# Two-layer modulated transformer trunk with dense feed-forward and top-two expert routing

A Trainium2 kernel in Tile, and a series of changes to it. Each change is traced through the code, then its result is given.

The kernel runs two mixer layers, a dense feed-forward and a layer of eight experts over 256 tokens, with TensorE accumulating in PSUM banks drawn by tag and VectorE and ScalarE draining them. In `moe`, each expert gathers its tokens through a one-hot matrix, goes through `up`, `mid` and `down` in four column groups, and is added back to `acc` by `scatter`. Weights stream on the SP queue into `ring`, 14 buffers borrowed from pools that earlier phases have left; the first loads are issued before a runtime branch and listed in `loaded`, and both branches read them. The branch on expert 0's token count runs expert 0 as `Large` or `Small`, and a later loop handles tokens beyond an expert's capacity. Semaphores come from the framework's tracking of tile accesses, and a tile's slot is released after the last instruction that accesses it.

## The kernel

This version passes the check below. Parts that the changes do not touch are left out, as marked.

~~~python
import math
from contextlib import ExitStack
import numpy as np
import concourse.bass as bass
import concourse.tile as tile
from concourse import mybir
F32 = mybir.dt.float32
F32R = mybir.dt.float32r
I32 = mybir.dt.int32
AF = mybir.ActivationFunctionType
OP = mybir.AluOpType
AX = mybir.AxisListType
P = 128
D = 1024
KT = 8
RAWS = 4
SPL = 3
SPLM = 1
RAWM = 2
QTAG = (("pj", "dn", "ns"), ("dn", "ns", "pj"))
NPE = (4, 4, 0, 2)
S = 256
NT = 2
PIN = 5416
FF = 3584
NE = 8
EPS = 1e-6
NEG = -1e30
MAGIC = 1597463007.0
BIGR = 12582912.0
O_Z, O_B, O_MG = 1536, 2048, 3368
NSA_W = O_MG - O_B
C_B, C_A, C_Q, C_CK, C_CV, C_SK, C_SV, C_WK, C_WV, C_NG = 0, 8, 16, 528, 656, 784, 912, 1040, 1168, 1296
# ... lines 34 to 73 left out
_, COFF = const_table()
NCONST = sum(n for _, n in COFF.values())
def trunk(ctx, tc, A, out, dbg=None, stop=None):
    nc = tc.nc
    dbg = dbg or (lambda name, ap: None)
    pool = lambda name, bufs=1, **k: ctx.enter_context(tc.tile_pool(name=name, bufs=bufs, **k))
# ... lines 80 to 84 left out
    BIG = ("L0", "L0b", "L1", "qk", "ge", "mg0")
    NSA = ("mt", "UU", "taba", "tabb", "tabca", "tabcb", "kT", "zb", "kd", "pr", "pT")
    cur = {}
    def bank(tag, name="ps"):
        if tag == "mi":
            seq["mi"] = seq.get("mi", -1) + 1
            tag = ("no", "pj", "pj")[seq["mi"] % 3]
        return cur["psum"].tile([P, 512], F32, tag=tag, name=name, bufs=cur["bufs"][tag])
    def psum_pool(name, **bufs):
        assert sum(bufs.values()) == 8
        es_ = ExitStack()
        cur["psum"] = es_.enter_context(tc.tile_pool(name=name, bufs=1, space=bass.MemoryType.PSUM))
        cur["bufs"] = bufs
        return es_
    mm = nc.tensor.matmul
    V, SC, G = nc.vector, nc.scalar, nc.gpsimd
    ct = cst.tile([P, NCONST], F32, name="ct")
    NC0 = 2 * P + 64
    nc.scalar.dma_start(ct[:, 0:NC0], A["consts"][:, 0:NC0])
    C = {k: ct[:, o:o + n] for k, (o, n) in COFF.items()}
    ident = C["ident"]
    ones = C["ones"]
    def tr(out_, in_, k=P):
        return nc.tensor.transpose(out_, in_, ident[:k, :k])
    def bc(ap, shape):
        return ap.to_broadcast(shape)
    def rsq(src, n, scale, name, post):
        ha = cst.tile([P, n], F32, tag=f"rsq_a{n}", name=name + "a", bufs=2)
        y = cst.tile([P, n], F32, tag=f"rsq_y{n}", name=name + "y", bufs=2)
        u = cst.tile([P, n], F32, tag=f"rsq_u{n}", name=name + "u", bufs=2)
# ... lines 115 to 130 left out
    ini = es0.enter_context(tc.tile_pool(name="init", bufs=1))
    r1 = ini.tile([P, P], F32, name="r1")
    r2 = ini.tile([P, P], F32, name="r2")
    r3 = ini.tile([P, P], F32, name="r3")
    rc = ini.tile([8, P], F32, name="rc")
    xtok = ini.tile([P, NT, D], F32, name="xtok")
# ... lines 137 to 143 left out
    posi = cst.tile([P, 3], I32, name="posi")
    vb = cst.tile([P, 2, 272], F32, name="vb")
# ... lines 146 to 149 left out
    cols = cst.tile([P, 3, P], F32, name="cols")
    pt = bank("dn", "pcol")
    cact = cst.tile([P, 8], F32, name="cact")
# ... lines 153 to 163 left out
    xT = cst.tile([P, KT, S], F32, name="xT")
    acc = act.tile([P, NT, D], F32, tag="acc", name="acc")
    wr = cst.tile([P, KT, NE], F32, name="wr")
    def slot_raw(name):
        more = cur.get("raw") or []
        i = seq["load"] = seq.get("load", -1) + 1
        i %= RAWS + len(more)
        if i < RAWS:
            return raws.tile([P, 2048], F32, tag="raw", name=name, bufs=RAWS)
        pl_, tag = more[i - RAWS]
        return pl_.tile([P, 2048], F32, tag=tag, name=name, bufs=1)
    def load(src, k, n, name, per=0):
        per = per or min(k, 2048 // n // 4 * 4)
        rs = []
        for k0 in range(0, k, per):
            r = slot_raw(name)
            m = min(per, k - k0)
            r = r[:, :m * n].rearrange("p (k n) -> p k n", k=m)
            nc.sync.dma_start(r, src[:, k0:k0 + m])
            rs.append(r)
        return lambda k_, n_=None: rs[k_ // per][:, k_ % per] if n_ is None else rs[k_ // per][:, k_ % per:k_ % per + n_]
    seq = {"split": 0}
    def split(src, shape, name):
# ... lines 187 to 193 left out
        hi = pl_.tile([P, 1072], F32R, tag="hi" + tag, name=name + "h", bufs=n)
        lo = pl_.tile([P, 1072], F32R, tag="lo" + tag, name=name + "l", bufs=n)
# ... lines 196 to 204 left out
    def mm3(o, w, x, start, stop):
        mm(o, w[0], x[0], start=start, stop=False, skip_group_check=True)
        mm(o, w[0], x[1], start=False, stop=False, skip_group_check=True)
        mm(o, w[1], x[0], start=False, stop=stop, skip_group_check=True)
    modc = [cst.tile([P, 48], F32, name=f"modc{l}") for l in range(2)]
    pend = []
    def ada(l, o, tag="pj", npe=0, turn=False):
        w = load(A["w_ada"][l][:, o:o + 512].rearrange("(k p) n -> p k n", p=P), KT, 512, f"ada{l}_{o}")
        acc = cur["tmp"].tile([P, 512], F32, tag="adacc", name=f"adacc{l}_{o}", bufs=2)
# ... lines 214 to 223 left out
    def flush():
# ... lines 225 to 231 left out
        if turn:
            red = cst.tile([P, 16], F32, tag="red", name="red", bufs=2)
            for i in range(2):
                tt = cur["tmp"].tile([P, S], F32, tag="ht", name="adat", bufs=3)
# ... lines 236 to 244 left out
    def norm_start(name, tag="dn", gather=False):
        pss = bank(tag, "pss")
        kept = []
        def add(k):
            sq = cur["tmp"].tile([P, S], F32, tag="ht", name=name + "s", bufs=3)
# ... lines 250 to 263 left out
    def norm_scale(sums, name):
        return rsq(sums[:, 0:NT], 2, 1.0 / D, name + "r", None)
    def norm_bc(r, tag="dn"):
        pb = bank(tag, "pb")
        for t in range(NT):
            tr(pb[:, t * P:(t + 1) * P], bc(r[:, t:t + 1], [P, P]))
        return pb
    def norm_mod(l, which, name, pb, part=None):
        sh, sc_ = (0, 8) if which == 0 else (24, 32)
        w = (n_mix if which == 0 else n_ffn)[:, l * 8:l * 8 + 8]
        if not part:
            cur["am"] = cst.tile([P, 8], F32, tag="am", name=name + "am", bufs=2)
            cur["hx"] = (act.tile([P, KT, S], F32R, tag="hh", name=name + "h"),
                         act.tile([P, KT, S], F32R, tag="hl", name=name + "l"))
# ... lines 278 to 283 left out
        for k in (*ks, None):
            if k is not None:
                s_ = modc[l][:, sh + k:sh + k + 1]
                f = cur["tmp"].tile([P, S], F32, tag="ht", name=name + "f", bufs=3)
# ... lines 288 to 293 left out
        return hh, hl
    def chunk_b(raw, x, c0=0, kk=KT, tag="pj", pb=None, ks=None):
        pb = bank(tag, "pj") if pb is None else pb
        for k4 in ks or range(0, kk, 4):
            hi, lo = split(raw(k4, 4)[:, :, c0:c0 + 256], (4, 256), "w")
            for k in range(4):
                for j in range(2):
                    c = slice(j * P, (j + 1) * P)
                    mm3(pb[:, j * S:(j + 1) * S], (hi[:, k, c], lo[:, k, c]), (x[0][:, k4 + k], x[1][:, k4 + k]),
                        start=(k4 + k == 0 and j == 0), stop=k4 + k == kk - 1)
        return pb
    def chunk_t(pb, raw, x, n, ks):
        for k4 in ks:
            hi, lo = split(raw(k4, 4), (4, n), "wn")
            for k in range(4):
                kt = k4 + k
                for t in range(NT):
                    s = slice(t * P, (t + 1) * P)
                    o = pb[t][:, 0:n]
                    mm(o, x[0][:, kt, s], hi[:, k], start=kt == 0, stop=False)
                    mm(o, x[0][:, kt, s], lo[:, k], start=False, stop=False)
                    mm(o, x[1][:, kt, s], hi[:, k], start=False, stop=kt == KT - 1)
    def win_cols(l, c0, n, k0=0):
        f = load(A["w_in"][l][k0 * P:, c0:c0 + n].rearrange("(k p) n -> p k n", p=P), KT - k0, n, f"win{l}_{c0}")
        return lambda k_, n_=None: f(k_ - k0, n_)
    def win_half(l, c0, n):
        return load(A["w_in"][l][0:D // 2, c0:c0 + n].rearrange("(k p) n -> p k n", p=P), 4, n, f"win{l}_{c0}")
    cs = cst.tile([P, 2, 3, 32], F32, name="cs")
# ... lines 322 to 325 left out
    def tables():
        posf = cst.tile([P, 3], F32, name="posf")
        G.tensor_copy(posf, posi)
        at = cur["tmp"].tile([P, 288], F32, tag="ang", name="ang")
# ... lines 330 to 352 left out
    def rope_tabs(l, mp):
        ta = mp.tile([P, NT, 3, 64], F32, tag="taba", name=f"taba{l}")
        tb = mp.tile([P, NT, 3, 64], F32, tag="tabb", name=f"tabb{l}")
        tca = mp.tile([P, 64], F32, tag="tabca", name=f"tabca{l}")
        tcb = mp.tile([P, 64], F32, tag="tabcb", name=f"tabcb{l}")
        def mk(a, b, w, t):
            for h in range(2):
                G.tensor_tensor(a[:, h * 32:h * 32 + 32], w[:, h * 32:h * 32 + 32], cs[:, 0, t], op=OP.mult)
                G.tensor_tensor(b[:, h * 32:h * 32 + 32], w[:, 32 - h * 32:64 - h * 32], cs[:, 1, t], op=OP.mult)
            G.tensor_scalar(b[:, 0:32], b[:, 0:32], -1.0, None, op0=OP.mult)
# ... lines 363 to 367 left out
    def mixer(l, hx, mp, late, begun=()):
        rd = lambda c0, n: win_cols(l, c0, n)
        es_ = ExitStack()
        mq = es_.enter_context(tc.tile_pool(name="nsa", bufs=1, side="right"))
        T = lambda shape, name, bufs=1, tag=None: (
            big if (tag or name) in BIG else mq if (tag or name) in NSA else mp).tile(
# ... lines 374 to 379 left out
        npk = T([P, NT, 536], "npk")
        def proj(dst, c0, n):
            o0 = O_B + c0 + {id(npb): 0, id(npc): C_CK, id(npk): C_SK}[id(dst)]
            half = o0 in begun
            pb = begun[o0] if half else [bank("pj", "pn") for _ in range(NT)]
            with tc.issue_after(cur["normed"]) if half else ExitStack():
                chunk_t(pb, win_cols(l, o0, n, 4 if half else 0), hx, n, (4,) if half else (0, 4))
            for t in range(NT):
                if dst is npc:
                    for d in range(2):
                        SC.activation(dst[:, t, :, d], pb[t][:, 0:n].rearrange("p (a d) -> p a d", a=4), AF.Copy)
                else:
                    SC.activation(dst[:, t, c0:c0 + n], pb[t][:, 0:n], AF.Copy)
        K_SV, K_WK, K_WV, K_NG = C_SV - C_SK, C_WK - C_SK, C_WV - C_SK, C_NG - C_SK
        proj(npb, 0, 264)
        sg = T([P, NT, 32], "sg")
        def sigm(d, src):
            SC.activation(d, src, AF.Exp, scale=-1.0)
            V.tensor_scalar(d, d, 1.0, None, op0=OP.add)
            V.reciprocal(d, d)
# ... lines 400 to 467 left out
        for a8 in range(2):
            w1s = []
            for kv in range(2):
                w1 = cur["tmp"].tile([P, 512], F32, tag="adacc", name=f"wc1{l}{kv}{a8}", bufs=2)
# ... lines 472 to 557 left out
        for s, src in ((1, kf), (0, qf)):
            for b in range(4):
                sq = cur["tmp"].tile([P, S], F32, tag="ht", name="sq", bufs=3)
# ... lines 561 to 577 left out
        X = bv
        kb = T([P, 4, S], "kb")
        masks = mq.tile([P, 2, P], F32R, tag="masks", name=f"masks{l}")
# ... lines 581 to 593 left out
        UU = T([P, 3, 16, 16], "UU")
# ... lines 595 to 597 left out
        LT = lambda t, hs_: L0[hs_.start // 4][:, :, 0, 0:P] if t == 0 else L1[:, hs_, 0]
# ... lines 599 to 690 left out
        W = T([P, 8, 64], "W", tag="cx")
# ... lines 692 to 724 left out
        for b in range(4):
            sq = cur["tmp"].tile([P, S], F32, tag="ht", name="sq", bufs=3)
# ... lines 727 to 827 left out
        bh = mp.tile([P, 4, S], F32R, tag="qT", name=f"obh{l}")
        bl = mp.tile([P, 4, S], F32R, tag="npk", name=f"obl{l}")
# ... lines 830 to 832 left out
        if l:
            early.append(es1.enter_context(tc.tile_pool(name="early", bufs=1, side="right")))
        def gates(half):
            m_ = T([P, KT, S], f"mg{half}", tag="ge" if half else None)
            for c in range(2):
                raw = rd(O_MG + half * D + c * 512, 512)
                for b in range(0, 4, 2):
                    SC.activation(m_[:, c * 4 + b:c * 4 + b + 2], v2(chunk_b(raw, hx, b * P)), AF.Tanh, scale=0.5)
                late(half * 3 + c)
            return m_
        def outproj(w, x, m_, half):
            for c in range(2):
                cw = slice(c * 512, (c + 1) * 512)
# ... lines 846 to 859 left out
        xhl = big.tile([P, 2, 4, S], F32R, tag="qk", name=f"oa{l}")
# ... lines 861 to 873 left out
        yh = act.tile([P, KT, S], F32R, tag="hh", name=f"yh{l}")
        yl = act.tile([P, KT, S], F32R, tag="hl", name=f"yl{l}")
# ... lines 876 to 880 left out
        if l:
# ... lines 882 to 888 left out
            am = cst.tile([P, 8], F32, tag="am", name="am", bufs=2)
# ... lines 890 to 915 left out
        def part(k):
            mm(pl[0:8, 0:S], wam[:, k], xT[:, k], start=k == 0, stop=k == KT - 1, skip_group_check=True)
# ... lines 918 to 938 left out
    def dense(hx, mp):
        py = [bank(t, "py") for t in ("dn", "dn", "dn", "no")]
        v2 = lambda ps_: ps_.rearrange("p (j s) -> p j s", j=2)
        more = [(0, 5120), (0, 5632)] + [(1, 512 * i) for i in range(12)]
        def up(c):
            cw = slice(c * 256, (c + 1) * 256)
            r1_ = load(A["w1_dense"][0][:, cw].rearrange("(k p) n -> p k n", p=P), KT, 256, f"w1_{c}")
            r3_ = load(A["w3_dense"][0][:, cw].rearrange("(k p) n -> p k n", p=P), KT, 256, f"w3_{c}")
            return [chunk_b(r_, hx) for r_ in (r1_, r3_)]
        def mid(pb):
            u = mp.tile([P, 2, S], F32, tag="mt", name="u", bufs=2)
            uh = mp.tile([P, 2, S], F32R, tag="pr", name="uh", bufs=2)
            ul = mp.tile([P, 2, S], F32R, tag="pT", name="ul", bufs=2)
            SC.activation(u, v2(pb[0]), AF.Silu)
            V.tensor_tensor(u, u, v2(pb[1]), op=OP.mult)
            SC.activation(uh, u, AF.Copy)
            V.tensor_tensor(ul, u, uh.bitcast(F32), op=OP.subtract)
            return uh, ul
        def down(c, uh, ul):
            r2_ = load(A["w2_dense"][0][c * 256:c * 256 + 256].rearrange("(j p) n -> p j n", p=P), 2, D, f"w2_{c}", 2)
            for j in range(2):
                hi, lo = split(r2_(j), (D,), "w2")
                for k in range(KT):
                    kc = slice(k * P, k * P + P)
                    mm3(py[k // 2][:, (k % 2) * S:(k % 2) * S + S], (hi[:, kc], lo[:, kc]), (uh[:, j], ul[:, j]),
                        start=(c == 0 and j == 0 and k % 2 == 0), stop=(c == 13 and j == 1))
        last = None
        for c in range(14):
# ... lines 967 to 970 left out
            with tc.issue_after(cur["normed"]):
                ada(*more[c], tag="ns", turn=True)
        down(*last)
        flush()
        add = norm_start("n2", "ns")
        for k in range(KT):
            V.scalar_tensor_tensor(xT[:, k], py[k // 2][:, (k % 2) * S:(k % 2) * S + S], modc[0][:, 40 + k:41 + k],
                                   xT[:, k], op0=OP.mult, op1=OP.add)
            add(k)
        return add
    def moe(mp, lg, rf, px, am, manual):
        T = lambda shape, name, dt=F32, bufs=1, tag=None: mp.tile(shape, dt, tag=tag or name, name=name, bufs=bufs)
        v4 = lambda ps_: ps_.rearrange("p (n i) -> p n i", n=4)
        W1, W3, W2 = (A[n][0] for n in ("w1_moe", "w3_moe", "w2_moe"))
        rank = T([P, NT, 8], "rank")
        sel = T([P, NT, 8], "sel")
        cmp_ = T([P, NT, 8, 8], "cmp", bufs=2, tag="u")
        eq = T([P, NT, 8, 8], "eq", bufs=2, tag="u")
        own, other = bc(lg[:, :, :, None], [P, NT, 8, 8]), bc(lg[:, :, None, :], [P, NT, 8, 8])
        V.tensor_tensor(eq, own, other, op=OP.is_equal)
        V.tensor_tensor(cmp_, own, other, op=OP.is_lt)
        V.tensor_tensor(eq, eq, bc(before[:, None], [P, NT, 8, 8]), op=OP.mult)
        V.tensor_tensor(cmp_, cmp_, eq, op=OP.add)
        V.tensor_reduce(rank, cmp_, axis=AX.X, op=OP.add)
        V.tensor_scalar(sel, rank, 2.0, None, op0=OP.is_lt)
        def one_hot(slot_e, small=False):
            oneh = T([P, NT, P], "oneh")
            for t in range(NT):
                if small:
                    V.tensor_scalar(oneh[:, t].rearrange("p (a i) -> p a i", a=2), bc(C["iota1"][:, None, 0:64], [P, 2, 64]),
                                    slot_e[:, t:t + 1], None, op0=OP.is_equal)
                else:
                    V.tensor_scalar(oneh[:, t], C["iota1"], slot_e[:, t:t + 1], None, op0=OP.is_equal)
            return oneh
        xr = act.tile([P, NT, D], F32, tag="hh", name="xr")
        for q, t, pt_ in px:
            cur["xr"] = SC.activation(xr[:, t, q * 512:q * 512 + 512], pt_, AF.Copy, scale=rf[:, t:t + 1]).ins
        for q, t, pt_ in px:
            SC.activation(acc[:, t, q * 512:q * 512 + 512], pt_, AF.Copy)
        mi = lambda name: bank("pj", name)
        def hidden():
            seq["ph"] = seq.get("ph", -1) + 1
            return bank(("dn", "dn", "dn", "no")[seq["ph"] % 4], "ph")
        pk = mi("pk")
        mm(pk[:, 0:8], C["upi"], sel[:, 0], start=True, stop=True)
        mm(pk[:, 8:16], ones, sel[:, 0], start=True, stop=False)
        mm(pk[:, 8:16], C["upi"], sel[:, 1], start=False, stop=True)
        mm(pk[:, 16:24], ones, sel[:, 0], start=True, stop=False)
        mm(pk[:, 16:24], ones, sel[:, 1], start=False, stop=True)
        cnt0 = T([P, 1], "cnt0", I32)
        V.tensor_copy(cnt0, pk[:, 16:17])
        slot = T([P, NT, 8], "slot")
        V.tensor_tensor(slot, sel, pk[:, 0:16].rearrange("p (t e) -> p t e", t=NT), op=OP.mult)
        def gathered(oneh, q, f):
            pg = mi("pg")
            for j in range(4):
                k = q * 4 + j
                for t in range(NT):
                    mm(pg[:, j * P:(j + 1) * P], xr[:, t, k * P:(k + 1) * P], oneh[:, t], start=t == 0, stop=t == NT - 1)
            for j in range(4):
                k = q * 4 + j
                V.tensor_scalar(f[j], pg[:, j * P:(j + 1) * P], am[:, k:k + 1], modc[1][:, 24 + k:25 + k],
                                op0=OP.mult, op1=OP.add)
        def gather(oneh, done=None):
            gh = T([P, KT, P], "gh", F32R)
            gl = T([P, KT, P], "gl", F32R)
            for q, (k0, n) in enumerate(((0, 4), (4, 4)) if done is None else ((0, 5), (5, 3))):
                ks = slice(k0, k0 + n)
                if done is None:
                    f = T([P, 4, P], "gf", F32, 2, tag="u")
                    gathered(oneh, q, [f[:, j] for j in range(4)])
                else:
                    f = done[q]
                SC.activation(gh[:, ks], f, AF.Copy)
                V.tensor_tensor(gl[:, ks], f, gh[:, ks].bitcast(F32), op=OP.subtract)
            return gh, gl
        def gather_small(oneh):
            g = T([P, KT, 64], "gs", tag="gh")
            pg = mi("pg")
            for k in range(KT):
                for t in range(NT):
                    mm(pg[:, k * 64:(k + 1) * 64], xr[:, t, k * P:(k + 1) * P], oneh[:, t, 0:64], start=t == 0, stop=t == NT - 1)
            for k in range(KT):
                V.tensor_scalar(g[:, k], pg[:, k * 64:(k + 1) * 64], am[:, k:k + 1], modc[1][:, 24 + k:25 + k],
                                op0=OP.mult, op1=OP.add)
            return [g[:, k] for k in range(KT)]
        def turned(oneh, dt=F32R):
            onet = T([P, S], "onet", dt, 2)
            pt_ = mi("pot")
            for t in range(NT):
                tr(pt_[:, t * P:(t + 1) * P], oneh[:, t])
            SC.activation(onet, pt_[:, 0:S], AF.Copy)
            return onet
        GRP = ((0, 1024), (1024, 1024), (2048, 1024), (3072, 512))
        def blocks(w, e, r0, n, c0, width, get):
            i = 0
            while i < n:
                m, r = loaded.pop(0) if loaded else fetch(w, e, r0 + i * P, 2048 // width, c0, width, get)
                for j in range(m):
                    yield r[:, j]
                i += m
        def fetch(w, e, a, per, c0, width, get):
            r = get().rearrange("p (k n) -> p k n", k=per)
            nc.sync.dma_start(r, w[bass.ds(e, 1), a:a + per * P, c0:c0 + width].rearrange("e (k p) n -> p (e k) n", p=P))
            return per, r
        class Large:
            def __init__(self, e, g, get):
                self.e, self.g, self.get, self.u, self.py = e, g, get, {}, None
            def up(self, q):
                c0, width = GRP[q]
                gh, gl = self.g
                self.ph = []
                for w in (W1, W3):
                    pa = [hidden() for _ in range(width // 512)]
                    for k, raw in enumerate(blocks(w, self.e, 0, KT, c0, width, self.get)):
                        cur["lo"] = V
                        hi, lo = split(raw, (width,), "wm")
                        for s_, d_ in ((gh, hi), (gl, hi), (gh, lo)):
                            for i, p_ in enumerate(pa):
                                mm(p_, s_[:, k], d_[:, i * 512:i * 512 + 512], start=k == 0 and d_ is hi and s_ is gh,
                                   stop=k == KT - 1 and d_ is lo)
                    self.ph.append(pa)
            def mid(self, q):
                if q == 0:
                    self.uu = T([P, 2, 8, P], "uu", F32R)
                uh, ul = self.u[q] = self.uu[:, 0], self.uu[:, 1]
                for i, (p1, p3) in enumerate(zip(*self.ph)):
                    u = T([P, 512], "u", F32, 2)
                    SC.activation(u, p1, AF.Silu)
                    V.tensor_tensor(u, u, p3, op=OP.mult)
                    pt_ = mi("put")
                    for j in range(4):
                        tr(pt_[:, j * P:(j + 1) * P], u[:, j * P:(j + 1) * P])
                    b = slice(4 * i, 4 * i + 4)
                    SC.activation(uh[:, b], v4(pt_), AF.Copy)
                    V.tensor_tensor(ul[:, b], v4(pt_), uh[:, b].bitcast(F32), op=OP.subtract)
            def down(self, q):
                c0, width = GRP[q]
                if q == 0:
                    self.py = [bank("ns", "py") for _ in range(2)]
                uh, ul = self.u[q]
                nb = width // P
                for j, raw in enumerate(blocks(W2, self.e, c0, nb, 0, D, self.get)):
                    cur["lo"] = V
                    hi, lo = split(raw, (D,), "w2")
                    for s_, d_ in ((uh, hi), (ul, hi), (uh, lo)):
                        for n, p_ in enumerate(self.py):
                            mm(p_, s_[:, j], d_[:, n * 512:n * 512 + 512], start=q + j == 0 and d_ is hi and s_ is uh,
                               stop=q == 3 and j == nb - 1 and d_ is lo)
            def scatter(self, n, onet, fin):
                y = T([P, 512], "u", F32, 2)
                V.tensor_tensor(y, self.py[n], gfr[n], op=OP.mult)
                yh, yl = T([P, 512], "yh", F32R), T([P, 512], "yl", F32R)
                SC.activation(yh, y, AF.Copy)
                V.tensor_tensor(yl, y, yh.bitcast(F32), op=OP.subtract)
                po = [mi("pso") for t in range(NT)]
                for i, y_ in enumerate((yh, yl)):
                    for t in range(NT):
                        mm(po[t], onet[:, t * P:(t + 1) * P], y_, start=i == 0, stop=i == 1)
                for t in range(NT):
                    fin(t, n, po[t])
        class Small:
            def __init__(self, e, g, get):
                self.e, self.g, self.get, self.u, self.py = e, g, get, {}, None
            def up(self, q):
                c0, width = GRP[q]
                h = width // 2
                self.ph = []
                for w in (W1, W3):
                    p_ = hidden()
                    for k, raw in enumerate(blocks(w, self.e, 0, KT, c0, width, self.get)):
                        for i in range(2):
                            mm(p_[i * 64:i * 64 + 64, 0:h], self.g[k], raw[:, i * h:i * h + h], start=k == 0, stop=k == KT - 1,
                               skip_group_check=True)
                    self.ph.append(p_)
            def mid(self, q):
                h = GRP[q][1] // 2
                nb = h // P
                u = T([P, 512], "u", F32, 2)
                p1, p3 = self.ph
                SC.activation(u[:, 0:h], p1[:, 0:h], AF.Silu)
                V.tensor_tensor(u[:, 0:h], u[:, 0:h], p3[:, 0:h], op=OP.mult)
                pt_ = mi("put")
                for j in range(nb):
                    tr(pt_[:, j * P:(j + 1) * P], u[:, j * P:(j + 1) * P])
                if q == 0:
                    self.uu = T([P, 2, 4, P], "us", tag="uu")
                ut = self.u[q] = self.uu[:, q % 2]
                SC.activation(ut[:, 0:nb], pt_[:, 0:h].rearrange("p (n i) -> p n i", n=nb), AF.Copy)
            def down(self, q):
                c0, width = GRP[q]
                if q == 0:
                    self.py = bank("ns", "py")
                nb = width // P
                for j, raw in enumerate(blocks(W2, self.e, c0, nb, 0, D, self.get)):
                    i, b = divmod(j, nb // 2)
                    for n in range(2):
                        mm(self.py[n * 64:n * 64 + 64], self.u[q][:, b, i * 64:i * 64 + 64], raw[:, n * 512:n * 512 + 512],
                           start=q + j == 0, stop=q == 3 and j == nb - 1, skip_group_check=True)
            def scatter(self, t, onet, fin):
                if t == 0:
                    self.y = T([P, 512], "yh")
                    V.tensor_tensor(self.y, self.py, gf2, op=OP.mult)
                po = [mi("pso") for n in range(2)]
                for n in range(2):
                    r = slice(n * 64, n * 64 + 64)
                    mm(po[n], onet[r, t * P:(t + 1) * P], self.y[r], start=True, stop=True)
                for n in range(2):
                    fin(t, n, po[n])
        gf2 = T([P, 512], "gf2")
        seq["m"] = 0
        cur["spl"] = mp
        ring = ([(big, t, 1) for t in BIG] + [(raws, "raw", RAWS)] * RAWS + [(act, "hl", 1)] + [(early[0], "rawm", RAWM)] * RAWM
                + [(None, xT.rearrange("p k s -> p (k s)"), 1)])
        ring = [tag if pl_ is None else pl_.tile([P, 2048], F32, tag=tag, name=f"m{i}", bufs=n)
                for i, (pl_, tag, n) in enumerate(ring)]
        def tiles():
            i = seq["m"]
            seq["m"] += 1
            return ring[i % len(ring)]
        def add_to(w, done=None):
            def fin(t, n, po):
                d = slice(n * 512, n * 512 + 512)
                V.scalar_tensor_tensor(acc[:, t, d], po, w(t), acc[:, t, d], op0=OP.mult, op1=OP.add)
                if done:
                    done(t, d)
            return fin
        o_ = out.rearrange("o (t p) d -> p (o t) d", p=P)
        def store(t, d):
            (nc.sync if t else nc.scalar).dma_start(o_[:, t, d], acc[:, t, d])
        SMALL = 4
        cnti = T([P, 1], "cnti", I32)
        ordi = T([P, 7], "ordi", I32)
        comb = T([P, NT, 8], "comb")
        late_ = T([P, NT, 8], "late")
        sp = T([P, NT, 7], "sp")
        cp = T([P, NT, 7], "cp")
        cnt = T([P, 8], "cnt")
        oneh = one_hot(slot[:, :, 0])
        g0 = (T([P, 5, P], "g0"), cols)
        g0k = [g0[0][:, k] for k in range(5)] + [g0[1][:, k] for k in range(3)]
        gathered(oneh, 0, g0k[0:4])
        gathered(oneh, 1, g0k[4:8])
        V.tensor_copy(cnt, pk[:, 16:24])
        manual.close()
        loaded = []
        for q in range(2):
            c0, width = GRP[q]
            for w in (W1, W3):
                for i in range(0, KT, 2):
                    if len(loaded) < len(ring):
                        loaded.append(fetch(w, 0, i * P, 2, c0, width, tiles))
        def rest(PLACE):
            r8 = T([P, 8], "r8")
            more, same_ = T([P, 8, 8], "more"), T([P, 8, 8], "same")
            own_, other_ = bc(cnt[:, :, None], [P, 8, 8]), bc(cnt[:, None, :], [P, 8, 8])
            V.tensor_tensor(more, own_, other_, op=OP.is_lt)
            V.tensor_tensor(same_, own_, other_, op=OP.is_equal)
            V.tensor_tensor(same_, same_, before, op=OP.mult)
            V.tensor_tensor(more, more, same_, op=OP.add)
            V.tensor_reduce(r8, more[:, :, 1:8], axis=AX.X, op=OP.add)
            perm = T([P, 7, 7], "perm")
            pe_ = T([P, 7, 7], "pe", tag="same")
            for i, place in enumerate(PLACE):
                V.tensor_scalar(perm[:, i], r8[:, 1:8], float(place), None, op0=OP.is_equal)
            of_ = T([P, 7], "of")
            V.tensor_tensor(pe_, perm, bc(C["iota8"][:, None, 1:8], [P, 7, 7]), op=OP.mult)
            V.tensor_reduce(of_, pe_, axis=AX.X, op=OP.add)
            V.tensor_copy(ordi, of_)
            def sorted_(dst, src):
                for t in range(NT):
                    V.tensor_tensor(pe_, perm, bc(src[:, t, None, 1:8], [P, 7, 7]), op=OP.mult)
                    V.tensor_reduce(dst[:, t], pe_, axis=AX.X, op=OP.add)
            sorted_(sp, slot)
            few = T([P, 8], "few")
            V.tensor_scalar(few, r8, float(SMALL), 64.0, op0=OP.is_ge, op1=OP.mult)
            V.memset(few[:, 0:1], 0.0)
            for t in range(NT):
                V.scalar_tensor_tensor(late_[:, t], slot[:, t], -128.0, few, op0=OP.add, op1=OP.add)
            V.tensor_tensor(cnt, cnt, few, op=OP.add)
            mx_ = T([P, 1], "mx")
            V.tensor_reduce(mx_, cnt, axis=AX.X, op=OP.max)
            V.tensor_copy(cnti, mx_)
            oh = [T([P, NT, 8], f"oh{i}") for i in range(2)]
            m = [T([P, NT], f"m{i}") for i in range(2)]
            wt = T([P, 2, NT], "wt")
            for i in range(2):
                V.tensor_scalar(oh[i], rank, float(i), None, op0=OP.is_equal)
                V.tensor_tensor(comb, lg, oh[i], op=OP.mult)
                V.tensor_reduce(m[i], comb, axis=AX.X, op=OP.add)
            V.tensor_tensor(wt[:, 1], m[1], m[0], op=OP.subtract)
            SC.activation(wt[:, 1], wt[:, 1], AF.Exp)
            V.tensor_scalar(wt[:, 0], wt[:, 1], 1.0, None, op0=OP.add)
            V.reciprocal(wt[:, 0], wt[:, 0])
            V.tensor_tensor(wt[:, 1], wt[:, 1], wt[:, 0], op=OP.mult)
            for i in range(2):
                V.tensor_tensor(oh[i], oh[i], bc(wt[:, i][:, :, None], [P, NT, 8]), op=OP.mult)
            V.tensor_tensor(comb, oh[0], oh[1], op=OP.add)
            dbg("comb", comb)
            sorted_(cp, comb)
            for n in range(2):
                r = slice(n * 64, n * 64 + 64)
                SC.activation(gf2[r], gfr[n][r], AF.Copy)
        weight = lambda i: (lambda t: cp[:, t, i - 1:i] if i else comb[:, t, 0:1])
        def experts(first, PLACE):
            kinds = [first] + [place >= SMALL for place in PLACE]
            if first:
                more = [(spl, t, SPL) for t in ("hi", "lo") * SPL] + [(mp, t, SPLM) for t in ("hi2", "lo2") * SPLM]
                blk = [(w, i * P, GRP[1]) for w in (W1, W3) for i in range(KT)][2 * (len(loaded) - KT):]
                blk += [(W2, i * P, (0, D)) for i in range(KT)]
                for (pl_, tag, n), (w, a, (c0, width)) in zip(more, blk):
                    loaded.append(fetch(w, 0, a, 1, c0, width, lambda: pl_.tile([P, 1072], F32, tag=tag, name="half", bufs=n)[:, 0:1024]))
            oneh = one_hot(slot[:, :, 0], first)
            g = [a[:, 0:64] for a in g0k] if first else gather(oneh, g0)
            prev = None
            for i, small in enumerate(kinds):
                if i == 0:
                    ex = (Small if small else Large)(0, g, tiles)
                else:
                    e = nc.values_load(ordi[0:1, i - 1:i], engines=[mybir.EngineType.SP], min_val=1, max_val=7,
                                       skip_runtime_bounds_check_because="it is the number of one of the experts 1 to 7")
                    ex = (Small if small else Large)(e, g, tiles)
                for q in range(4):
                    ex.up(q)
                    if i + q == 0:
                        onet = turned(oneh, F32 if first else F32R)
                        rest(PLACE)
                    if q == 0:
                        ex.mid(0)
                    if q < 2 and prev:
                        prev.scatter(q, lonet, add_to(weight(i - 1)))
                    if q == 0:
                        continue
                    if q == 3 and i < NE - 1:
                        oneh = one_hot(sp[:, :, i], kinds[i + 1])
                    ex.down(q - 1)
                    ex.mid(q)
                    if q == 3 and i < NE - 1:
                        g = (gather_small if kinds[i + 1] else gather)(oneh)
                        lonet, onet = onet, turned(oneh, F32 if kinds[i + 1] else F32R)
                ex.down(3)
                prev = ex
            for n in range(2):
                prev.scatter(n, onet, add_to(weight(NE - 1), store))
        was, had = dict(seq), list(loaded)
        few0 = nc.values_load(cnt0[0:1, 0:1], min_val=0, max_val=S)
        with tc.If(few0 > 64) as branch:
            experts(False, (4, 0, 1, 5, 2, 3, 6))
        with branch.Else():
            seq.update(was)
            loaded[:] = had
            experts(True, (0, 4, 1, 2, 5, 3, 6))
        mx = nc.values_load(cnti[0:1, 0:1], min_val=0, max_val=S + 64)
        with tc.If(mx > P):
            with tc.For_i(0, NE, 1) as ev:
                es_ = T([P, NT], "es")
                ec = T([P, NT], "ec")
                V.tensor_copy(es_, late_[:, :, bass.ds(ev, 1)].rearrange("p t o -> p (t o)"))
                V.tensor_copy(ec, comb[:, :, bass.ds(ev, 1)].rearrange("p t o -> p (t o)"))
                oneh = one_hot(es_)
                g = gather(oneh)
                onet = turned(oneh)
                ex = Large(ev, g, lambda: raws.tile([P, 2048], F32, tag="raw", name="ro", bufs=RAWS))
                for q in range(4):
                    ex.up(q)
                    ex.mid(q)
                    ex.down(q)
                for n in range(2):
                    ex.scatter(n, onet, add_to(lambda t: ec[:, t:t + 1]))
            for n in range(2):
                for t in range(NT):
                    store(t, slice(n * 512, n * 512 + 512))
    cur["tmp"] = ini
    cur["raw"] = [(ini, f"more{i}") for i in range(4)]
    def small(part):
        dma = nc.sync.dma_start
        if part == 0:
            ps_ = A["positions"]
            dma(posi[:, 0:2], ps_.rearrange("o (t p) -> p (o t)", p=P))
            dma(posi[0:30, 2:3], bass.AP(tensor=ps_.tensor, offset=ps_.offset + 31, ap=[[0, 2], [16, 15], [1, 1]]))
            dma(r2[0:96], A["conv_w"].rearrange("l w (a p) -> (l w a) p", p=P))
            dn = A["dn_norm"]
            dma(r2[96:98].rearrange("l (h d) -> l h d", h=2),
                bass.AP(tensor=dn.tensor, offset=dn.offset, ap=[[64, 2], [0, 2], [1, 64]]))
        else:
            dma(r3[0:64], A["cmp_pos"].rearrange("l k (a b) d -> (l k a) (b d)", b=2))
        for name, o, n in ((("a_log", 0, 8), ("dt_bias", 8, 8)), (("q_norm", 16, 64), ("k_norm", 80, 192)))[part]:
            src = A[name]
            dma(vb[:, :, o:o + n], bass.AP(tensor=src.tensor, offset=src.offset, ap=[[0, P], [n, 2], [1, n]]))
        if part:
            dma(wr, A["w_router"][0].rearrange("(k p) e -> p k e", p=P))
    def columns(j, r, tag="dn"):
        pt = bank(tag, "pcol")
        tr(pt[:, 0:P], r)
        SC.activation(cols[:, j], pt[:, 0:P], AF.Copy)
# ... lines 1366 to 1372 left out
    ss = cst.tile([P, NT], F32, name="ss")
    for t in range(NT):
        SC.activation(cur["tmp"].tile([P, D], F32, tag="sqx", name="sqx"), xtok[:, t], AF.Square, accum_out=ss[:, t:t + 1])
# ... lines 1376 to 1381 left out
    pbs = ini.tile([P, S], F32, name="pbs")
# ... lines 1383 to 1410 left out
    with tc.tile_pool(name="mix", bufs=1) as mp:
        cur["tmp"] = mp
        for l in range(2):
            if l:
                hx = norm_mod(l, 0, f"hm{l}", norm_bc(norm_scale(add.sums, f"hm{l}")))
            def late(i):
                if l == 0:
                    for j in ((0, 1), (2,), (), (3,), (4, 5), ())[i]:
                        ada(0, 2048 + 512 * j)
# ... lines 1420 to 1426 left out
            if l == 0:
                hx = norm_mod(l, 1, f"hf{l}", norm_bc(norm_scale(add.sums, f"hf{l}")))
                cur["raw"] = [(big, t) for t in BIG]
                with tc.tile_pool(name="dense", bufs=1) as mq:
# ... lines 1431 to 1439 left out
    with tc.tile_pool(name="moe", bufs=1) as mp:
# ... lines 1441 to 1444 left out
_INS = ["x", "c", "positions", "w_ada", "b_ada", "norm_mix", "norm_ffn", "w_in", "conv_w", "a_log", "dt_bias", "dn_norm",
        "cmp_pos", "w_cmp1", "w_cmp2", "q_norm", "k_norm", "w_oa", "w_ob", "w_out", "w1_dense", "w3_dense", "w2_dense",
        "w_router", "w1_moe", "w3_moe", "w2_moe"]
def kernel(**inputs):
# ... lines 1449 to 1452 left out
    for name in _INS + ["consts"]:
        a = const_table()[0] if name == "consts" else np.ascontiguousarray(inputs[name])
        arrays[f"in_{name}_dram"] = a
        args[name] = nc.dram_tensor(f"in_{name}_dram", a.shape, mybir.dt.from_np(a.dtype), kind="ExternalInput").ap()
    out = nc.dram_tensor("out_0_dram", (1, S, D), F32, kind="ExternalOutput").ap()
# ... lines 1458 to 1462 left out
~~~

## The check

Each version is built for the chip and then run in the instruction-level simulator with its race detector on. The run must end, and the outputs must be finite and agree with the reference within bounds. A version can fail by a data race (a PSUM bank conflict among them), a semaphore race, a deadlock, NaN or inf, wrong values, a read of memory that it has not written, or a refusal by the build. The simulator fills memory that was never written with NaN and refuses most reads of bytes that still belong to an earlier tile. Tile gives a tile its slot at its first write; tiles of one tag take their slots in the order in which the code first writes them, while other ready work may be reordered; a deadlock over slots is found when the kernel is built.

## Change 1, to the kernel above

~~~diff
--- before.py
+++ after.py
@@ -1021,26 +1021,21 @@
         V.tensor_copy(cnt0, pk[:, 16:17])
         slot = T([P, NT, 8], "slot")
         V.tensor_tensor(slot, sel, pk[:, 0:16].rearrange("p (t e) -> p t e", t=NT), op=OP.mult)
-        def gathered(oneh, q, f):
-            pg = mi("pg")
-            for j in range(4):
-                k = q * 4 + j
-                for t in range(NT):
-                    mm(pg[:, j * P:(j + 1) * P], xr[:, t, k * P:(k + 1) * P], oneh[:, t], start=t == 0, stop=t == NT - 1)
-            for j in range(4):
-                k = q * 4 + j
-                V.tensor_scalar(f[j], pg[:, j * P:(j + 1) * P], am[:, k:k + 1], modc[1][:, 24 + k:25 + k],
-                                op0=OP.mult, op1=OP.add)
-        def gather(oneh, done=None):
+        def gather(oneh):
             gh = T([P, KT, P], "gh", F32R)
             gl = T([P, KT, P], "gl", F32R)
-            for q, (k0, n) in enumerate(((0, 4), (4, 4)) if done is None else ((0, 5), (5, 3))):
-                ks = slice(k0, k0 + n)
-                if done is None:
-                    f = T([P, 4, P], "gf", F32, 2, tag="u")
-                    gathered(oneh, q, [f[:, j] for j in range(4)])
-                else:
-                    f = done[q]
+            for q in range(2):
+                pg = mi("pg")
+                for j in range(4):
+                    k = q * 4 + j
+                    for t in range(NT):
+                        mm(pg[:, j * P:(j + 1) * P], xr[:, t, k * P:(k + 1) * P], oneh[:, t], start=t == 0, stop=t == NT - 1)
+                f = T([P, 4, P], "gf", F32, 2, tag="u")
+                ks = slice(q * 4, q * 4 + 4)
+                for j in range(4):
+                    k = q * 4 + j
+                    V.tensor_scalar(f[:, j], pg[:, j * P:(j + 1) * P], am[:, k:k + 1], modc[1][:, 24 + k:25 + k],
+                                    op0=OP.mult, op1=OP.add)
                 SC.activation(gh[:, ks], f, AF.Copy)
                 V.tensor_tensor(gl[:, ks], f, gh[:, ks].bitcast(F32), op=OP.subtract)
             return gh, gl
@@ -1053,7 +1048,7 @@
             for k in range(KT):
                 V.tensor_scalar(g[:, k], pg[:, k * 64:(k + 1) * 64], am[:, k:k + 1], modc[1][:, 24 + k:25 + k],
                                 op0=OP.mult, op1=OP.add)
-            return [g[:, k] for k in range(KT)]
+            return g
         def turned(oneh, dt=F32R):
             onet = T([P, S], "onet", dt, 2)
             pt_ = mi("pot")
@@ -1061,18 +1056,19 @@
                 tr(pt_[:, t * P:(t + 1) * P], oneh[:, t])
             SC.activation(onet, pt_[:, 0:S], AF.Copy)
             return onet
+        def held(k):
+            return tc.issue_after(cur["squared"] if k < 3 else cur["xr"]) if k > 1 else ExitStack()
         GRP = ((0, 1024), (1024, 1024), (2048, 1024), (3072, 512))
         def blocks(w, e, r0, n, c0, width, get):
-            i = 0
-            while i < n:
-                m, r = loaded.pop(0) if loaded else fetch(w, e, r0 + i * P, 2048 // width, c0, width, get)
-                for j in range(m):
+            per = 2048 // width
+            for i in range(0, n, per):
+                r = loaded.pop(0) if loaded else fetch(w, e, r0 + i * P, per, c0, width, get)
+                for j in range(per):
                     yield r[:, j]
-                i += m
         def fetch(w, e, a, per, c0, width, get):
             r = get().rearrange("p (k n) -> p k n", k=per)
             nc.sync.dma_start(r, w[bass.ds(e, 1), a:a + per * P, c0:c0 + width].rearrange("e (k p) n -> p (e k) n", p=P))
-            return per, r
+            return r
         class Large:
             def __init__(self, e, g, get):
                 self.e, self.g, self.get, self.u, self.py = e, g, get, {}, None
@@ -1140,7 +1136,7 @@
                     p_ = hidden()
                     for k, raw in enumerate(blocks(w, self.e, 0, KT, c0, width, self.get)):
                         for i in range(2):
-                            mm(p_[i * 64:i * 64 + 64, 0:h], self.g[k], raw[:, i * h:i * h + h], start=k == 0, stop=k == KT - 1,
+                            mm(p_[i * 64:i * 64 + 64, 0:h], self.g[:, k], raw[:, i * h:i * h + h], start=k == 0, stop=k == KT - 1,
                                skip_group_check=True)
                     self.ph.append(p_)
             def mid(self, q):
@@ -1206,11 +1202,6 @@
         sp = T([P, NT, 7], "sp")
         cp = T([P, NT, 7], "cp")
         cnt = T([P, 8], "cnt")
-        oneh = one_hot(slot[:, :, 0])
-        g0 = (T([P, 5, P], "g0"), cols)
-        g0k = [g0[0][:, k] for k in range(5)] + [g0[1][:, k] for k in range(3)]
-        gathered(oneh, 0, g0k[0:4])
-        gathered(oneh, 1, g0k[4:8])
         V.tensor_copy(cnt, pk[:, 16:24])
         manual.close()
         loaded = []
@@ -1274,14 +1265,8 @@
         weight = lambda i: (lambda t: cp[:, t, i - 1:i] if i else comb[:, t, 0:1])
         def experts(first, PLACE):
             kinds = [first] + [place >= SMALL for place in PLACE]
-            if first:
-                more = [(spl, t, SPL) for t in ("hi", "lo") * SPL] + [(mp, t, SPLM) for t in ("hi2", "lo2") * SPLM]
-                blk = [(w, i * P, GRP[1]) for w in (W1, W3) for i in range(KT)][2 * (len(loaded) - KT):]
-                blk += [(W2, i * P, (0, D)) for i in range(KT)]
-                for (pl_, tag, n), (w, a, (c0, width)) in zip(more, blk):
-                    loaded.append(fetch(w, 0, a, 1, c0, width, lambda: pl_.tile([P, 1072], F32, tag=tag, name="half", bufs=n)[:, 0:1024]))
             oneh = one_hot(slot[:, :, 0], first)
-            g = [a[:, 0:64] for a in g0k] if first else gather(oneh, g0)
+            g = (gather_small if first else gather)(oneh)
             prev = None
             for i, small in enumerate(kinds):
                 if i == 0:
~~~

The change drops the gather before the branch into `g0` and `cols` and the half-slot prefetch, gathering expert 0 inside `experts`, with `blocks` using a fixed `per`. Two things are to be checked: whether every entry of `loaded` is consumed in fetch order with the `per` it was fetched with, and whether `xr`, `oneh` and a `pj` bank are available to the gather inside either branch.

The early loop runs over `q`, then `(W1, W3)`, then `range(0, KT, 2)`, and stops at `len(ring)`: 6 `BIG`, 4 `raw`, 1 `hl`, 2 `rawm` and `xT` make 14. That is 8 entries for `q` = 0 and 4 + 2 for `q` = 1, each holding two blocks of width 1024. `up(0)` and `up(1)` have width 1024, so `per = 2048 // width` is 2 and they pop 4, 4, 4 and 2 in that same order. The last two `W3` pairs are fetched. `loaded` is empty before `down(0)` and before width 512 makes `per` 4. `loaded[:] = had` gives `Else` the same list, so every entry meets its rows.

`xr` is written by the `px` loop before the branch and only read afterwards. Each branch writes its own `oneh`, all 128 columns; `gather` or `gather_small` and `turned` read it before the next `one_hot` at `q == 3`. `pk` is last read by `V.tensor_copy(cnt, pk[:, 16:24])` before the branch, and each `pg` is drained before the following `pj` tile. `self.g[:, k]` indexes the returned `[P, KT, 64]` tile, and the gather has all its inputs.

Verdict: it passes the check.

Result: the version passed the check.

## Change 2, on top of change 1

~~~diff
--- before.py
+++ after.py
@@ -1056,8 +1056,6 @@
                 tr(pt_[:, t * P:(t + 1) * P], oneh[:, t])
             SC.activation(onet, pt_[:, 0:S], AF.Copy)
             return onet
-        def held(k):
-            return tc.issue_after(cur["squared"] if k < 3 else cur["xr"]) if k > 1 else ExitStack()
         GRP = ((0, 1024), (1024, 1024), (2048, 1024), (3072, 512))
         def blocks(w, e, r0, n, c0, width, get):
             per = 2048 // width
@@ -1178,12 +1176,13 @@
         cur["spl"] = mp
         ring = ([(big, t, 1) for t in BIG] + [(raws, "raw", RAWS)] * RAWS + [(act, "hl", 1)] + [(early[0], "rawm", RAWM)] * RAWM
                 + [(None, xT.rearrange("p k s -> p (k s)"), 1)])
-        ring = [tag if pl_ is None else pl_.tile([P, 2048], F32, tag=tag, name=f"m{i}", bufs=n)
-                for i, (pl_, tag, n) in enumerate(ring)]
         def tiles():
             i = seq["m"]
             seq["m"] += 1
-            return ring[i % len(ring)]
+            if i == 3:
+                return T([P, 2048], "m3", tag="uu")
+            pl_, tag, n = ring[(i - (i > 3)) % len(ring)]
+            return tag if pl_ is None else pl_.tile([P, 2048], F32, tag=tag, name=f"m{i}", bufs=n)
         def add_to(w, done=None):
             def fin(t, n, po):
                 d = slice(n * 512, n * 512 + 512)
@@ -1209,7 +1208,7 @@
             c0, width = GRP[q]
             for w in (W1, W3):
                 for i in range(0, KT, 2):
-                    if len(loaded) < len(ring):
+                    if len(loaded) < len(ring) + 1:
                         loaded.append(fetch(w, 0, i * P, 2, c0, width, tiles))
         def rest(PLACE):
             r8 = T([P, 8], "r8")
@@ -1304,7 +1303,7 @@
         with branch.Else():
             seq.update(was)
             loaded[:] = had
-            experts(True, (0, 4, 1, 2, 5, 3, 6))
+            experts(True, (0, 4, 1, 5, 2, 3, 6))
         mx = nc.values_load(cnti[0:1, 0:1], min_val=0, max_val=S + 64)
         with tc.If(mx > P):
             with tc.For_i(0, NE, 1) as ev:
~~~

The change makes `tiles()` allocate a new tile on each call except those that return the `xT` view, puts one early load under tag `uu`, and reorders the `Else` places. Two things are to be checked: whether a ring slot loaded before the branch and read in both branches can be released when the first branch needs it again, and whether `m3` gives up the `uu` slot before `mid(0)` writes there.

With `len(ring) + 1` the early loop makes 15 calls of `tiles()`, numbered 0 to 14, where call 3 makes `m3` under tag `uu` and call 14 returns the `xT` view. `had` keeps all 15, and `loaded[:] = had` makes `Else` read them in `up(0)` and `up(1)`. The first branch pops 8 + 4 + 3, so the last `W3` pair of its `up(1)` is call 15: `(i - (i > 3)) % len(ring)` is 14 % 14 = 0, tag `L0`, one slot.

That call creates a new tile, so it needs the slot of `m0`. `m0` is released after its last reader, which is in `Else`. A conditional block is scheduled as a unit, so `Else` follows the complete `If`, and the `If` contains the waiting fetch. One slot, one holder: the circle is closed, and the fetches for `L0b`, `L1` and the rest stand the same way.

`m3` holds the fourth `W1` pair, which `Else` also pops. The first branch's `mid(0)` wants the single `uu` slot for `self.uu`, and it waits in the same circle. The new places are still a permutation of 0 to 6 and play no part.

Verdict: it deadlocks.

Result: the version deadlocked.

~~~text
DeadlockException: Deadlock detected!
Tile m15_10421 (needed by I-10422, InstDMACopy from kernel.py::1068) is waiting for a slot of tag 'L0' of pool 'big' (bufs=1); all of that tag's slots are held by m0_9947.
Tile m16_10445 (needed by I-10446, InstDMACopy from kernel.py::1068) is waiting for a slot of tag 'L0b' of pool 'big' (bufs=1); all of that tag's slots are held by m1_9949.
Tile m17_10467 (needed by I-10468, InstDMACopy from kernel.py::1068) is waiting for a slot of tag 'L1' of pool 'big' (bufs=1); all of that tag's slots are held by m2_9951.
Tile m18_10489 (needed by I-10490, InstDMACopy from kernel.py::1068) is waiting for a slot of tag 'qk' of pool 'big' (bufs=1); all of that tag's slots are held by m4_9955.
[cut]
~~~

## Change 3, on top of change 1

This one passes the check and is taken as given; a later change starts from it.

~~~diff
--- before.py
+++ after.py
@@ -1056,8 +1056,6 @@
                 tr(pt_[:, t * P:(t + 1) * P], oneh[:, t])
             SC.activation(onet, pt_[:, 0:S], AF.Copy)
             return onet
-        def held(k):
-            return tc.issue_after(cur["squared"] if k < 3 else cur["xr"]) if k > 1 else ExitStack()
         GRP = ((0, 1024), (1024, 1024), (2048, 1024), (3072, 512))
         def blocks(w, e, r0, n, c0, width, get):
             per = 2048 // width
@@ -1178,6 +1176,7 @@
         cur["spl"] = mp
         ring = ([(big, t, 1) for t in BIG] + [(raws, "raw", RAWS)] * RAWS + [(act, "hl", 1)] + [(early[0], "rawm", RAWM)] * RAWM
                 + [(None, xT.rearrange("p k s -> p (k s)"), 1)])
+        uu = T([P, 2048], "uu")
         ring = [tag if pl_ is None else pl_.tile([P, 2048], F32, tag=tag, name=f"m{i}", bufs=n)
                 for i, (pl_, tag, n) in enumerate(ring)]
         def tiles():
~~~

## Change 4, on top of change 3

~~~diff
--- before.py
+++ after.py
@@ -1176,7 +1176,6 @@
         cur["spl"] = mp
         ring = ([(big, t, 1) for t in BIG] + [(raws, "raw", RAWS)] * RAWS + [(act, "hl", 1)] + [(early[0], "rawm", RAWM)] * RAWM
                 + [(None, xT.rearrange("p k s -> p (k s)"), 1)])
-        uu = T([P, 2048], "uu")
         ring = [tag if pl_ is None else pl_.tile([P, 2048], F32, tag=tag, name=f"m{i}", bufs=n)
                 for i, (pl_, tag, n) in enumerate(ring)]
         def tiles():
@@ -1303,7 +1302,7 @@
         with branch.Else():
             seq.update(was)
             loaded[:] = had
-            experts(True, (0, 4, 1, 2, 5, 3, 6))
+            experts(True, (0, 4, 1, 5, 2, 3, 6))
         mx = nc.values_load(cnti[0:1, 0:1], min_val=0, max_val=S + 64)
         with tc.If(mx > P):
             with tc.For_i(0, NE, 1) as ev:
~~~

The change removes the unused tile `uu` and passes `experts` a different place order in the `Else` branch. Two things are to be checked: whether `rest` and `kinds` derive the same expert sizes from the new `PLACE`, and whether the shared tags `gh`, `uu`, `yh` and `ns` free their slots in time for the new sequence of `Large` and `Small`.

`rest(PLACE)` builds `perm` row i from `r8 == PLACE[i]`, and `ordi`, `sp` and `cp` all come from `perm`; expert i reads `ordi[0:1, i - 1:i]` and `cp[:, t, i - 1:i]`. The tuple (0, 4, 1, 5, 2, 3, 6) holds each of 0 to 6 once. `kinds` marks `place >= SMALL` and `few` marks `r8` >= `SMALL`, so ranks 4, 5 and 6 have 64 columns in both. The sizes agree, and only the order changes: S L S L S L L S.

The next `gather` or `gather_small` writes `gh` after `ex.up(3)`, its last reader. `uu` is taken in `mid(0)` and last read in `ex.down(3)`, which precedes the next expert's `mid(0)`. `prev.scatter` runs at `q` = 0 and 1; `Small` reads its `yh` in both calls, `Large` finishes one `yh` per call, and the next scatter comes an expert later. `self.py` is drained by these scatters before `ex.down(0)` takes `ns`, two banks for `Large` and one for `Small`.

Each slot is thus freed by earlier code whichever kind follows. The removed `uu` tile was never written, so it held no slot.

Verdict: it passes the check.

Result: the version passed the check.

## Change 5, to the kernel above

~~~diff
--- before.py
+++ after.py
@@ -986,6 +986,9 @@
         sel = T([P, NT, 8], "sel")
         cmp_ = T([P, NT, 8, 8], "cmp", bufs=2, tag="u")
         eq = T([P, NT, 8, 8], "eq", bufs=2, tag="u")
+        most = T([P, 8], "most")
+        G.memset(most, 128.0)
+        G.memset(most[:, 0:1], 64.0)
         own, other = bc(lg[:, :, :, None], [P, NT, 8, 8]), bc(lg[:, :, None, :], [P, NT, 8, 8])
         V.tensor_tensor(eq, own, other, op=OP.is_equal)
         V.tensor_tensor(cmp_, own, other, op=OP.is_lt)
@@ -1017,8 +1020,6 @@
         mm(pk[:, 8:16], C["upi"], sel[:, 1], start=False, stop=True)
         mm(pk[:, 16:24], ones, sel[:, 0], start=True, stop=False)
         mm(pk[:, 16:24], ones, sel[:, 1], start=False, stop=True)
-        cnt0 = T([P, 1], "cnt0", I32)
-        V.tensor_copy(cnt0, pk[:, 16:17])
         slot = T([P, NT, 8], "slot")
         V.tensor_tensor(slot, sel, pk[:, 0:16].rearrange("p (t e) -> p t e", t=NT), op=OP.mult)
         def gathered(oneh, q, f):
@@ -1167,11 +1168,11 @@
                     for n in range(2):
                         mm(self.py[n * 64:n * 64 + 64], self.u[q][:, b, i * 64:i * 64 + 64], raw[:, n * 512:n * 512 + 512],
                            start=q + j == 0, stop=q == 3 and j == nb - 1, skip_group_check=True)
-            def scatter(self, t, onet, fin):
+            def scatter(self, t, onet, fin, last=False):
                 if t == 0:
                     self.y = T([P, 512], "yh")
                     V.tensor_tensor(self.y, self.py, gf2, op=OP.mult)
-                po = [mi("pso") for n in range(2)]
+                po = [hidden() if last else mi("pso") for n in range(2)]
                 for n in range(2):
                     r = slice(n * 64, n * 64 + 64)
                     mm(po[n], onet[r, t * P:(t + 1) * P], self.y[r], start=True, stop=True)
@@ -1197,7 +1198,7 @@
             return fin
         o_ = out.rearrange("o (t p) d -> p (o t) d", p=P)
         def store(t, d):
-            (nc.sync if t else nc.scalar).dma_start(o_[:, t, d], acc[:, t, d])
+            (nc.sync if t == d.start // 512 else nc.scalar).dma_start(o_[:, t, d], acc[:, t, d])
         SMALL = 4
         cnti = T([P, 1], "cnti", I32)
         ordi = T([P, 7], "ordi", I32)
@@ -1205,13 +1206,21 @@
         late_ = T([P, NT, 8], "late")
         sp = T([P, NT, 7], "sp")
         cp = T([P, NT, 7], "cp")
+        oneh = one_hot(slot[:, :, 0])
         cnt = T([P, 8], "cnt")
-        oneh = one_hot(slot[:, :, 0])
+        over = [T([P, 8], f"over{i}") for i in range(2)]
+        need = T([P, 1], "need")
+        needi = T([P, 1], "needi", I32)
+        V.tensor_copy(cnt, pk[:, 16:24])
+        V.tensor_tensor(over[0], cnt, most, op=OP.is_gt)
+        V.tensor_scalar(over[1], cnt, 64.0, None, op0=OP.is_gt)
+        V.scalar_tensor_tensor(over[0], over[0], 8.0, over[1], op0=OP.mult, op1=OP.add)
+        V.tensor_reduce(need, over[0], axis=AX.X, op=OP.add)
+        V.tensor_copy(needi, need)
         g0 = (T([P, 5, P], "g0"), cols)
         g0k = [g0[0][:, k] for k in range(5)] + [g0[1][:, k] for k in range(3)]
         gathered(oneh, 0, g0k[0:4])
         gathered(oneh, 1, g0k[4:8])
-        V.tensor_copy(cnt, pk[:, 16:24])
         manual.close()
         loaded = []
         for q in range(2):
@@ -1311,35 +1320,37 @@
                 ex.down(3)
                 prev = ex
             for n in range(2):
-                prev.scatter(n, onet, add_to(weight(NE - 1), store))
+                prev.scatter(n, onet, add_to(weight(NE - 1), store), last=n == 1)
+        def left_over():
+            mx = nc.values_load(cnti[0:1, 0:1], min_val=0, max_val=S + 64)
+            with tc.If(mx > P):
+                with tc.For_i(0, NE, 1) as ev:
+                    es_ = T([P, NT], "es")
+                    ec = T([P, NT], "ec")
+                    V.tensor_copy(es_, late_[:, :, bass.ds(ev, 1)].rearrange("p t o -> p (t o)"))
+                    V.tensor_copy(ec, comb[:, :, bass.ds(ev, 1)].rearrange("p t o -> p (t o)"))
+                    oneh = one_hot(es_)
+                    g = gather(oneh)
+                    onet = turned(oneh)
+                    ex = Large(ev, g, lambda: raws.tile([P, 2048], F32, tag="raw", name="ro", bufs=RAWS))
+                    for q in range(4):
+                        ex.up(q)
+                        ex.mid(q)
+                        ex.down(q)
+                    for n in range(2):
+                        ex.scatter(n, onet, add_to(lambda t: ec[:, t:t + 1]))
+                for n in range(2):
+                    for t in range(NT):
+                        store(t, slice(n * 512, n * 512 + 512))
         was, had = dict(seq), list(loaded)
-        few0 = nc.values_load(cnt0[0:1, 0:1], min_val=0, max_val=S)
-        with tc.If(few0 > 64) as branch:
+        many = nc.values_load(needi[0:1, 0:1], min_val=0, max_val=72)
+        with tc.If(many > 4) as branch:
             experts(False, (4, 0, 1, 5, 2, 3, 6))
+            left_over()
         with branch.Else():
             seq.update(was)
             loaded[:] = had
             experts(True, (0, 4, 1, 2, 5, 3, 6))
-        mx = nc.values_load(cnti[0:1, 0:1], min_val=0, max_val=S + 64)
-        with tc.If(mx > P):
-            with tc.For_i(0, NE, 1) as ev:
-                es_ = T([P, NT], "es")
-                ec = T([P, NT], "ec")
-                V.tensor_copy(es_, late_[:, :, bass.ds(ev, 1)].rearrange("p t o -> p (t o)"))
-                V.tensor_copy(ec, comb[:, :, bass.ds(ev, 1)].rearrange("p t o -> p (t o)"))
-                oneh = one_hot(es_)
-                g = gather(oneh)
-                onet = turned(oneh)
-                ex = Large(ev, g, lambda: raws.tile([P, 2048], F32, tag="raw", name="ro", bufs=RAWS))
-                for q in range(4):
-                    ex.up(q)
-                    ex.mid(q)
-                    ex.down(q)
-                for n in range(2):
-                    ex.scatter(n, onet, add_to(lambda t: ec[:, t:t + 1]))
-            for n in range(2):
-                for t in range(NT):
-                    store(t, slice(n * 512, n * 512 + 512))
     cur["tmp"] = ini
     cur["raw"] = [(ini, f"more{i}") for i in range(4)]
     def small(part):
~~~

The change selects the branch by `needi`, moves the overflow loop into the first branch as `left_over`, copies `cnt` earlier, and alters the final scatter's banks and store queues. Two things are to be checked: whether `needi` exceeds 4 for every routing the `Else` branch cannot hold, and whether `left_over` can get `raw` slots while `ring` tiles are also used in `Else`.

`need` sums 8 for every count above `most` (64 for expert 0, 128 for the others) and 1 for every count above 64. An expert 0 above 64, or another above 128, gives at least 9. Five of experts 1 to 7 above 64 give at least 5. With `need` of 4 or less, at most four of them exceed 64 and `r8` puts those in ranks 0 to 3, which are `Large`. `Else` therefore never lacks room, and 8 * 8 + 8 = 72 matches `max_val`.

`left_over` stands inside the first branch, where `loaded` has been emptied. Its first `up(0)` block calls `fetch`, whose `get` makes a new `ro` tile of tag `raw` with `RAWS` = 4 slots. All four slots belong to `ring` entries 6 to 9. `loaded[:] = had` lets `Else` read entries 6 and 7 in `up(0)` and 8 and 9 in `up(1)`, so none is released before `Else`.

`Else` is scheduled only after the whole `If`, the `If` contains `ro`, and `ro` waits for a slot that only `Else` frees. Only one branch would execute at run time, but slots are assigned across both, so the build finds no schedule.

Verdict: it deadlocks.

Result: the version deadlocked.

~~~text
DeadlockException: Deadlock detected!
Tile ro_16455 (needed by I-16394, BassTileConditionalBlock from kernel.py::1326) is waiting for a slot of tag 'raw' of pool 'raws' (bufs=4); all of that tag's slots are held by m6_9945, m7_9946, m8_9947, m9_9948.
If the tiles on a line above must be live at the same time, raise bufs= for their tag or give some of them another tag.
  line 1469, in kernel: with tile.TileContext(nc, schedule_with_timeline_sim=True) as tc, ExitStack() as ctx:
~~~

## Change 6, to the kernel above

~~~diff
--- before.py
+++ after.py
@@ -986,6 +986,9 @@
         sel = T([P, NT, 8], "sel")
         cmp_ = T([P, NT, 8, 8], "cmp", bufs=2, tag="u")
         eq = T([P, NT, 8, 8], "eq", bufs=2, tag="u")
+        most = T([P, 8], "most")
+        G.memset(most, 128.0)
+        G.memset(most[:, 0:1], 64.0)
         own, other = bc(lg[:, :, :, None], [P, NT, 8, 8]), bc(lg[:, :, None, :], [P, NT, 8, 8])
         V.tensor_tensor(eq, own, other, op=OP.is_equal)
         V.tensor_tensor(cmp_, own, other, op=OP.is_lt)
@@ -1017,8 +1020,6 @@
         mm(pk[:, 8:16], C["upi"], sel[:, 1], start=False, stop=True)
         mm(pk[:, 16:24], ones, sel[:, 0], start=True, stop=False)
         mm(pk[:, 16:24], ones, sel[:, 1], start=False, stop=True)
-        cnt0 = T([P, 1], "cnt0", I32)
-        V.tensor_copy(cnt0, pk[:, 16:17])
         slot = T([P, NT, 8], "slot")
         V.tensor_tensor(slot, sel, pk[:, 0:16].rearrange("p (t e) -> p t e", t=NT), op=OP.mult)
         def gathered(oneh, q, f):
@@ -1167,11 +1168,11 @@
                     for n in range(2):
                         mm(self.py[n * 64:n * 64 + 64], self.u[q][:, b, i * 64:i * 64 + 64], raw[:, n * 512:n * 512 + 512],
                            start=q + j == 0, stop=q == 3 and j == nb - 1, skip_group_check=True)
-            def scatter(self, t, onet, fin):
+            def scatter(self, t, onet, fin, last=False):
                 if t == 0:
                     self.y = T([P, 512], "yh")
                     V.tensor_tensor(self.y, self.py, gf2, op=OP.mult)
-                po = [mi("pso") for n in range(2)]
+                po = [hidden() if last else mi("pso") for n in range(2)]
                 for n in range(2):
                     r = slice(n * 64, n * 64 + 64)
                     mm(po[n], onet[r, t * P:(t + 1) * P], self.y[r], start=True, stop=True)
@@ -1197,7 +1198,7 @@
             return fin
         o_ = out.rearrange("o (t p) d -> p (o t) d", p=P)
         def store(t, d):
-            (nc.sync if t else nc.scalar).dma_start(o_[:, t, d], acc[:, t, d])
+            (nc.sync if t == d.start // 512 else nc.scalar).dma_start(o_[:, t, d], acc[:, t, d])
         SMALL = 4
         cnti = T([P, 1], "cnti", I32)
         ordi = T([P, 7], "ordi", I32)
@@ -1205,8 +1206,17 @@
         late_ = T([P, NT, 8], "late")
         sp = T([P, NT, 7], "sp")
         cp = T([P, NT, 7], "cp")
+        oneh = one_hot(slot[:, :, 0])
         cnt = T([P, 8], "cnt")
-        oneh = one_hot(slot[:, :, 0])
+        over = [T([P, 8], f"over{i}") for i in range(2)]
+        need = T([P, 1], "need")
+        needi = T([P, 1], "needi", I32)
+        V.tensor_copy(cnt, pk[:, 16:24])
+        V.tensor_tensor(over[0], cnt, most, op=OP.is_gt)
+        V.tensor_scalar(over[1], cnt, 64.0, None, op0=OP.is_gt)
+        V.scalar_tensor_tensor(over[0], over[0], 8.0, over[1], op0=OP.mult, op1=OP.add)
+        V.tensor_reduce(need, over[0], axis=AX.X, op=OP.add)
+        V.tensor_copy(needi, need)
         g0 = (T([P, 5, P], "g0"), cols)
         g0k = [g0[0][:, k] for k in range(5)] + [g0[1][:, k] for k in range(3)]
         gathered(oneh, 0, g0k[0:4])
@@ -1311,35 +1321,37 @@
                 ex.down(3)
                 prev = ex
             for n in range(2):
-                prev.scatter(n, onet, add_to(weight(NE - 1), store))
+                prev.scatter(n, onet, add_to(weight(NE - 1), store), last=n == 1)
+        def left_over():
+            mx = nc.values_load(cnti[0:1, 0:1], min_val=0, max_val=S + 64)
+            with tc.If(mx > P):
+                with tc.For_i(0, NE, 1) as ev:
+                    es_ = T([P, NT], "es")
+                    ec = T([P, NT], "ec")
+                    V.tensor_copy(es_, late_[:, :, bass.ds(ev, 1)].rearrange("p t o -> p (t o)"))
+                    V.tensor_copy(ec, comb[:, :, bass.ds(ev, 1)].rearrange("p t o -> p (t o)"))
+                    oneh = one_hot(es_)
+                    g = gather(oneh)
+                    onet = turned(oneh)
+                    ex = Large(ev, g, lambda: raws.tile([P, 2048], F32, tag="raw", name="ro", bufs=RAWS))
+                    for q in range(4):
+                        ex.up(q)
+                        ex.mid(q)
+                        ex.down(q)
+                    for n in range(2):
+                        ex.scatter(n, onet, add_to(lambda t: ec[:, t:t + 1]))
+                for n in range(2):
+                    for t in range(NT):
+                        store(t, slice(n * 512, n * 512 + 512))
         was, had = dict(seq), list(loaded)
-        few0 = nc.values_load(cnt0[0:1, 0:1], min_val=0, max_val=S)
-        with tc.If(few0 > 64) as branch:
+        many = nc.values_load(needi[0:1, 0:1], min_val=0, max_val=72)
+        with tc.If(many > 4) as branch:
             experts(False, (4, 0, 1, 5, 2, 3, 6))
+            left_over()
         with branch.Else():
             seq.update(was)
             loaded[:] = had
             experts(True, (0, 4, 1, 2, 5, 3, 6))
-        mx = nc.values_load(cnti[0:1, 0:1], min_val=0, max_val=S + 64)
-        with tc.If(mx > P):
-            with tc.For_i(0, NE, 1) as ev:
-                es_ = T([P, NT], "es")
-                ec = T([P, NT], "ec")
-                V.tensor_copy(es_, late_[:, :, bass.ds(ev, 1)].rearrange("p t o -> p (t o)"))
-                V.tensor_copy(ec, comb[:, :, bass.ds(ev, 1)].rearrange("p t o -> p (t o)"))
-                oneh = one_hot(es_)
-                g = gather(oneh)
-                onet = turned(oneh)
-                ex = Large(ev, g, lambda: raws.tile([P, 2048], F32, tag="raw", name="ro", bufs=RAWS))
-                for q in range(4):
-                    ex.up(q)
-                    ex.mid(q)
-                    ex.down(q)
-                for n in range(2):
-                    ex.scatter(n, onet, add_to(lambda t: ec[:, t:t + 1]))
-            for n in range(2):
-                for t in range(NT):
-                    store(t, slice(n * 512, n * 512 + 512))
     cur["tmp"] = ini
     cur["raw"] = [(ini, f"more{i}") for i in range(4)]
     def small(part):
~~~

The change selects the branch by `needi`, moves the overflow loop into the first branch as `left_over`, and copies `pk` into `cnt` both before and after `gathered`. Two things are to be checked: whether the `raw` slots that `ring` holds for both branches are free when `left_over` asks for them, and whether `pk` still holds the counts at the second copy into `cnt`.

`ring` entries 6 to 9 are the four `raw` tiles, made once before the branch and filled by the early loop. Both branches access them: `experts(False, ...)` pops them, and after `loaded[:] = had` the `Else` pops the same four in `up(0)` and `up(1)` and then rewrites them through `tiles()`. Their last accessor is thus in `Else`. `left_over()` is called inside the first branch with `loaded` empty, so its first `W1` block goes to `fetch`, and `raws.tile` with name `ro` asks for a fifth `raw` tile where `RAWS` is 4.

No slot is free. `ro` waits for an entry's release, the release waits for `Else`, `Else` is placed after the complete `If`, and the `If` is incomplete without `ro`. The circle closes at the nested `tc.If(mx > P)`.

Five matmuls write `pk`, and nothing writes it afterwards. `Large.scatter` alternates matmuls over two `pso` tiles, so tag `pj` has at least two banks; `pk` keeps one while `gathered` drains each `pg` in another. The second copy rewrites `cnt` with equal counts and is harmless, but the kernel cannot be built.

Verdict: it deadlocks.

Result: the version deadlocked.

~~~text
DeadlockException: Deadlock detected!
Tile ro_16456 (needed by I-16395, BassTileConditionalBlock from kernel.py::1327) is waiting for a slot of tag 'raw' of pool 'raws' (bufs=4); all of that tag's slots are held by m6_9945, m7_9946, m8_9947, m9_9948.
If the tiles on a line above must be live at the same time, raise bufs= for their tag or give some of them another tag.
  line 1470, in kernel: with tile.TileContext(nc, schedule_with_timeline_sim=True) as tc, ExitStack() as ctx:
~~~
